# A change to a kernel

A Trainium2 kernel in raw Bass for eight cores. Each change is traced through the code before it is run; then its result is given, and at the end why.

## The inputs

From the reference program:

~~~python
D_MODEL = 1024
BATCH = 1
SEQ = 1024
DEPTH = 1
HEAD_DIM = D_MODEL // 16
ATTN_HEADS = 8
ATTN_KV_HEADS = 2
ATTN_GROUP = ATTN_HEADS // ATTN_KV_HEADS
ATTN_WIDTH = ATTN_HEADS * HEAD_DIM
KV_WIDTH = ATTN_KV_HEADS * HEAD_DIM
WINDOW = 128
BLOCK = 128
ROPE_THETA = 10000.0
POOL_WINDOWS = (2, 4, 8, 16)
POOL_GROUPS = 4
POOL_WIDTH = D_MODEL - ATTN_WIDTH
POOL_CH = POOL_WIDTH // POOL_GROUPS
MIX_WIDTH = ATTN_WIDTH + POOL_WIDTH
IN_WIDTH = ATTN_WIDTH + 2 * KV_WIDTH + POOL_WIDTH
PEER_HEADS = 8
PEER_N_KEYS = 128
PEER_N_EXPERTS = PEER_N_KEYS * PEER_N_KEYS
PEER_TOPK = 16
PEER_QDIM = 256
PEER_HALF = PEER_QDIM // 2
PEER_CHUNK = 128
DEEPNORM_ALPHA = (2.0 * DEPTH) ** 0.25
DEEPNORM_BETA = (8.0 * DEPTH) ** -0.25
LN_EPS = 1e-5
kernel_name = "hybrid_swa_sink_pool_peer_deepnorm_adaln"
_drawn_inputs = setup_inputs
def setup_inputs(seed: int = 0) -> dict:
    key = jax.random.key(seed)
    ks = jax.random.split(key, 20)
    def nrm(k, shape, s):
        return jax.random.normal(k, shape, jnp.float32) * s
    col_scale = jnp.concatenate([
        jnp.ones((ATTN_WIDTH + KV_WIDTH,), jnp.float32),
        jnp.full((KV_WIDTH + POOL_WIDTH,), DEEPNORM_BETA, jnp.float32)])
    return {
        "x": nrm(ks[0], (BATCH, SEQ, D_MODEL), 1.0),
        "c": nrm(ks[1], (BATCH, D_MODEL), 1.0),
        "w_ada": nrm(ks[2], (DEPTH, D_MODEL, 6 * D_MODEL), 0.1 * D_MODEL ** -0.5),
        "b_ada": nrm(ks[3], (DEPTH, 6 * D_MODEL), 0.02),
        "w_in": nrm(ks[4], (DEPTH, D_MODEL, IN_WIDTH), D_MODEL ** -0.5) * col_scale,
        "attn_sinks": nrm(ks[5], (DEPTH, ATTN_HEADS), 1.0),
        "w_pool": nrm(ks[6], (DEPTH, POOL_GROUPS, POOL_CH, POOL_CH), POOL_CH ** -0.5),
        "pool_scale": 1.0 + nrm(ks[7], (DEPTH, POOL_WIDTH), 0.02),
        "w_out": nrm(ks[8], (DEPTH, MIX_WIDTH, D_MODEL), DEEPNORM_BETA * MIX_WIDTH ** -0.5),
        "ln1_g": 1.0 + nrm(ks[9], (DEPTH, D_MODEL), 0.02),
        "ln1_b": nrm(ks[10], (DEPTH, D_MODEL), 0.02),
        "w_pq": nrm(ks[11], (DEPTH, D_MODEL, PEER_HEADS * PEER_QDIM), D_MODEL ** -0.5),
        "peer_k1": nrm(ks[12], (DEPTH, PEER_N_KEYS, PEER_HALF), PEER_HALF ** -0.5),
        "peer_k2": nrm(ks[13], (DEPTH, PEER_N_KEYS, PEER_HALF), PEER_HALF ** -0.5),
        "peer_u": nrm(ks[14], (DEPTH, PEER_N_EXPERTS, D_MODEL), D_MODEL ** -0.5),
        "peer_v": nrm(ks[15], (DEPTH, PEER_N_EXPERTS, D_MODEL), DEEPNORM_BETA),
        "ln2_g": 1.0 + nrm(ks[16], (DEPTH, D_MODEL), 0.02),
        "ln2_b": nrm(ks[17], (DEPTH, D_MODEL), 0.02),
    }
def setup_inputs(seed=0):
    import zlib
    import numpy as np
    out = dict(_drawn_inputs(seed))
    spreads = {}
    factors = {'attn_sinks': 8.0, 'pool_scale': 3.447, 'ln2_g': 2.86, 'ln2_b': 2.874}
    for name, (base, spread) in spreads.items():
        noise = np.random.default_rng([zlib.crc32(name.encode()), seed]).standard_normal(out[name].shape)
        drawn = base * np.exp(spread * noise) if base else spread * noise
        out[name] = __import__('jax').numpy.asarray(drawn.astype(out[name].dtype))
    for name, factor in factors.items():
        out[name] = (out[name] * factor).astype(out[name].dtype)
    return out
~~~

## The kernel

This version passes the check below. Parts that the changes do not touch are left out, as marked.

~~~python
from contextlib import ExitStack
import concourse.bass as bass
from concourse import mybir
ALU = mybir.AluOpType
ACT = mybir.ActivationFunctionType
AX = mybir.AxisListType
F32 = mybir.dt.float32
U32 = mybir.dt.uint32
CORES = 8
P = 128
D = 1024
DC = D // P
NB = 512
HD = 64
HALF = HD // 2
HEADS, KV_HEADS = 8, 2
QW, KVW = HEADS * HD, KV_HEADS * HD
ROTATED = HEADS + KV_HEADS
POOLS = (2, 4, 8, 16)
PG = len(POOLS)
PW = D - QW
QKV_W = QW + 2 * KVW
IN_W = QKV_W + PW
PEER_HEADS, KEYS, TOPK = 8, 128, 16
HALF_Q = 128
STEPS = PEER_HEADS * TOPK
FIRST = 2
ALPHA = 2.0 ** 0.25
EPS = 1e-5
NEG = -1e30
LOWEST = -3.0e38
RECTS = ((0, 2, 16), (2, 5, 5), (5, 8, 2), (8, 16, 1))
CAND = sum((a1 - a0) * w for a0, a1, w in RECTS)
SHIFT1, SCALE1, GATE1, SHIFT2, SCALE2, GATE2 = range(6)
KIND_ORDER = (SCALE1, SHIFT1, GATE1, SCALE2, SHIFT2, GATE2)
PIECE_J = 2
PIECES = DC // PIECE_J
ROWS = ("ln1_g", "ln1_b", "ln2_g", "ln2_b", GATE1, SCALE2, SHIFT2, GATE2)
ROW = {name: n for n, name in enumerate(ROWS)}
C_IDENT = 0
C_COUNT = C_IDENT + P
C_WIDTH = C_COUNT + CAND
M_MASK = 0
M_BAND = M_MASK + 2 * P
M_COS = M_BAND + PG * 2 * P
M_SIN = M_COS + 2 * HALF
M_WIDTH = M_SIN + 2 * HALF
PREV, OWN = 0, 1
OUT_PARTS = (slice(0, 5 * P), slice(5 * P, D))
SLOT = 2 * D
TILE = P // 2
PAIRED = 120
FOLD_AT = PAIRED + 4
HOT = 16
PER_SLOT = 2
HOT_SLOTS = HOT // PER_SLOT
RING = 15
NORM_AT = 105
UP, PICK, DOWN, MOD = "up", "pick", "down", "modulation"
UP_AFTER = (7, 7, 13, 19, 23, 29, 33, 39)
DOWN_AFTER = tuple(k | 1 for k in range(103, 103 + 2 * HOT_SLOTS, 2))
MOD_AFTER = (59, 65, 71, 77)
GATE_AT = MOD_AFTER[-1] + 3
EARLY_ROUTES, SECOND_ROUTE = 2, 3
ROUTE_AFTER = dict(zip(range(EARLY_ROUTES, PEER_HEADS), (8, 16, 24, 32, 40, 48)))
SOFT_AFTER = {21: (2, 3), 37: (4, 5), 52: (6, 7)}
SHARE_AFTER = {23: (2, 3), 39: (4, 5), 54: (6, 7)}
HALVES_AFTER, TURN_AT, SPREAD_FROM = 54, 55, 57
PAIRS_BY_QUERY = {7: 4}
PICKS_BY_QUERY = 2 * sum(PAIRS_BY_QUERY.values())
SOFT_BY_QUERY = {3: 0}
GELU_AT = UP_AFTER[-1] + 3
BATCH, GROUP = 4, 32
BATCHES, GROUPS, PER_GROUP = P // BATCH, P // GROUP, GROUP // BATCH
ROW_BUFS = 6
WEIGHT_LAG = 3
COLD = float(KEYS * KEYS)
def ring_order():
    order = [(UP, n) for n, k in enumerate(UP_AFTER) if k < 0]
    for k in range(STEPS):
        order.append((PICK, k))
        order += [(UP, n) for n, after in enumerate(UP_AFTER) if after == k]
        order += [(DOWN, n) for n, after in enumerate(DOWN_AFTER) if after == k]
        order += [(MOD, n) for n, after in enumerate(MOD_AFTER) if after == k]
    return order
ORDER = ring_order()
TURN = {event: n for n, event in enumerate(ORDER)}
def spread_after(b):
    return SPREAD_FROM + 1 * b // 1
def arrived(turn):
    return 16 * sum({PICK: 1, MOD: 0}.get(ORDER[n][0], PER_SLOT) for n in range(turn % RING, turn + 1, RING))
def on_vector(kind, n):
    return kind in (SCALE1, SHIFT1, GATE1, SCALE2) or (kind == SHIFT2 and n < PIECES - 1)
def pieces_used(kind, n):
    order = [(k, m) for k in KIND_ORDER for m in range(PIECES) if on_vector(k, m) == on_vector(kind, n)]
    return order.index((kind, n)) + 1
class Chain:
    def __init__(self, eng, sem):
        self.eng, self.sem, self.n = eng, sem, 0
    def step(self, ins):
        ins.then_inc(self.sem, 1)
        self.n += 1
    def wait(self):
        self.eng.wait_ge(self.sem, self.n)
    def link(self, ins):
        self.step(ins)
        self.wait()
def build(nc, d):
    with ExitStack() as ctx:
        sb = lambda n, s, t=F32: ctx.enter_context(nc.sbuf_tensor(n, s, t))
        sem = lambda n: ctx.enter_context(nc.semaphore(n))
        spare = sb("spare", [P, SLOT])
        early, win = sb("early", [P, 4 * SLOT]), sb("w_in_then_mix_then_wpq", [P, 5 * SLOT])
# ... lines 114 to 123 left out
        wpq = [s.rearrange("p (j n) -> p j n", j=DC) for s in (*ada_slot[0:3], *in_slot)]
        slots = [ada_slot[3], early[:, 3 * SLOT:4 * SLOT], *out_slot[0:2], spare[:, :], *ada_slot[0:3], *out_slot[2:4], *in_slot]
        hot_w = early[:, 0:HOT * P].rearrange("p (c t) -> p c t", c=HOT)
        uT = early[:, HOT * P:HOT * P + 2 * D].rearrange("p (b j e) -> p b j e", b=2, j=DC)
        one_col = early[:, HOT * P:HOT * P + 2 * GROUP * HOT].rearrange("p (b t c) -> p b t c", b=2, t=GROUP)
        ln2 = early[:, HOT * P:HOT * P + 2 * D].rearrange("p (a n) -> p a n", a=2)
        one_row = early[:, HOT * P + D:3 * SLOT].rearrange("p (b t e) -> p b t e", b=ROW_BUFS, t=BATCH)
        at = [0]
        def mix_buffer(width):
            at[0] += width
            return win[:, at[0] - width:at[0]]
        s_all = mix_buffer(HEADS * 2 * P).rearrange("p (h k) -> p h k", h=HEADS)
        rot_a, rot_b, qk = (mix_buffer((ROTATED + KV_HEADS) * HD) for _ in range(3))
# ... lines 137 to 139 left out
        at[0] = DC * QKV_W
# ... lines 141 to 144 left out
        const, mix_const = sb("const", [P, C_WIDTH]), sb("mix_const", [P, M_WIDTH])
        ident, count = const[:, C_IDENT:C_IDENT + P], const[:, C_COUNT:C_COUNT + CAND]
# ... lines 147 to 150 left out
        x, z, h2 = sb("x", [P, D]), sb("z", [P, D]), sb("h2", [P, D])
        h2T, keysT = sb("h2T", [P, DC, P]), sb("keysT", [P, 2, KEYS])
        sink, small, w_pool, pool_col = sb("sink", [P, HEADS]), sb("small", [P, 5, HEADS]), sb("w_pool", [P, PG, P]), sb("pool_col", [P, PG])
        stats, mv, rstd, power = sb("stats", [P, 2, 2, 6]), sb("mean_var", [P, 2, 2]), sb("rstd", [P, 2, 2]), sb("power", [P, 1])
        peer_qT, score = sb("peer_qT", [P, 2, 2, P]), sb("score", [P, PEER_HEADS, 2, KEYS])
# ... lines 156 to 162 left out
        hid, act_u, weight, diag = sb("hid", [P, STEPS]), sb("act_u", [P, STEPS]), sb("weight", [P, STEPS]), sb("diag", [P, 4, P])
        tile_diag = diag[:, :, :].rearrange("p b (c t) -> p (b c) t", c=2)
# ... lines 165 to 168 left out
        turn_keys, square, key_of_rank, before = (z[:, n * P:(n + 1) * P] for n in range(4))
        junk = z[:, 4 * P:5 * P]
        is_hot = mix_const[:, 0:TOPK * HOT].rearrange("p (k c) -> p k c", k=TOPK)
        shares = mix_const[:, 512:640]
        by_pick = mix_const[:, 640:1024].rearrange("p (a t) -> p a t", a=3)
        half_u, half_f = sb("half_u", [P, 2, P], U32), mix_const[:, 1024:1280].rearrange("p (a k) -> p a k", a=2)
        ident_tile, paired = sb("ident_tile", [P, TILE]), score[:, :, :, :].rearrange("p h a k -> p (h a k)")
        ps = ctx.enter_context(nc.psum_tensor("ps", [P, 8 * NB], F32))
        bank = lambda b, n=1: ps[:, b * NB:(b + n) * NB]
        c_in, head_in, b_in, xT_in, mix_in = sem("c_in"), sem("head_in"), sem("b_in"), sem("xT_in"), sem("mix_in")
        keys_in, w_out_in, out_stored = sem("keys_in"), sem("w_out_in"), sem("out_stored")
        w_qkv_in, w_pin_in = [sem(f"w_qkv_in{n}") for n in range(PIECES)], sem("w_pin_in")
        ada_in = [sem(f"ada_in{n}") for n in range(PIECES)]
        wpq_in = [sem(f"wpq_in{h}") for h in range(PEER_HEADS)]
# ... lines 183 to 194 left out
        y_done, mixb_ready, pv_done, mixa_ready = sem("y_done"), sem("mixb_ready"), sem("pv_done"), sem("mixa_ready")
        gate_done, gate_ready, scale2_done, shift2_done = sem("gate_done"), sem("gate_ready"), sem("scale2_done"), sem("shift2_done")
        out_done, var_ready, rstd_ready, h2_ready = sem("out_done"), sem("var_ready"), sem("rstd_ready"), sem("h2_ready")
        h2_turned, h2T_ready, x1_ready = sem("h2_turned"), sem("h2T_ready"), sem("x1_ready")
        q_done, qT_ready, key_scores_done, score_ready = sem("q_done"), sem("qT_ready"), sem("key_scores_done"), sem("score_ready")
        top_ready, soft_done, route_ready, gates_ready = sem("top_ready"), sem("soft_done"), sem("route_ready"), sem("gates_ready")
        hid_ready, gelu_done, weight_ready, diag_ready = sem("hid_ready"), sem("gelu_done"), sem("weight_ready"), sem("diag_ready")
        spare_clear = sem("spare_clear")
        by_pick_taken = sem("by_pick_taken")
        late_row_copied = sem("late_row_copied")
        gate2_in = [sem(f"gate2_in{n}") for n in range(PIECES)]
        slot_free, out_ready = sem("slot_free"), sem("out_ready")
        square_ready, norms_done, rank_ready, hot_keys_done, up_ready = sem("square_ready"), sem("norms_done"), sem("rank_ready"), sem("hot_keys_done"), sem("up_ready")
        u_turned, uT_ready, hot_hid_done, hot_gelu_done = sem("u_turned"), sem("uT_ready"), sem("hot_hid_done"), sem("hot_gelu_done")
        halves_ready, by_pick_turned, row_ones_ready = sem("halves_ready"), sem("by_pick_turned"), sem("row_ones_ready")
        spread_done, hot_w_ready, down_ready = sem("spread_done"), sem("hot_w_ready"), sem("down_ready")
        tile_ready, paired_copied = sem("tile_ready"), sem("paired_copied")
# ... lines 212 to 214 left out
        def _(sp):
            def load_kind(kind, first=0, end=PIECES):
                for n in range(first, end):
                    if kind != KIND_ORDER[0]:
                        before = KIND_ORDER[KIND_ORDER.index(kind) - 1]
                        sp.wait_ge(ada_by_dve if on_vector(before, n) else ada_by_pe, pieces_used(before, n))
                    sp.dma_start(wada[:, n, :, :], d["w_ada"][kind, n]).then_inc(ada_in[n], 16)
            sp.dma_start(c_col[:, :], d["c"]).then_inc(c_in, 16)
# ... lines 223 to 268 left out
            def root(n):
                pool.wait_ge(var_ready, n + 1)
                nc.gpsimd.tensor_tensor(rstd[:, n, 0:1], rstd[:, n, 1:2], power[:, :], ALU.pow).then_inc(rstd_ready, 1)
# ... lines 272 to 288 left out
            def gather_hot(turn, n, index):
                slot = slot_of(turn)
                for c in range(PER_SLOT):
                    pool.indirect_dma_start(slots[slot][:, c * D:(c + 1) * D], None, by_half,
                                            bass.IndirectOffsetOnAxis(ap=index[:, n * PER_SLOT + c:n * PER_SLOT + c + 1], axis=0),
                                            bounds_check=2 * KEYS * KEYS - 1, oob_is_err=False).then_inc(uv_in[slot], 16)
            def gather_pick(turn, k):
                if k % TOPK in (0, FIRST):
                    pool.wait_ge(route_ready, 2 * (k // TOPK) + (1 if k % TOPK == 0 else 2))
                slot = slot_of(turn)
                if k == STEPS - 1:
                    for part, landed in ((0, uv_in[slot]), (1, last_v_in)):
                        pool.indirect_dma_start(slots[slot][:, part * D:(part + 1) * D], None, by_half,
                                                bass.IndirectOffsetOnAxis(ap=last_u[:, part:part + 1], axis=0),
                                                bounds_check=2 * KEYS * KEYS - 1, oob_is_err=False).then_inc(landed, 16)
                else:
                    pool.indirect_dma_start(slots[slot], None, d["uv"], bass.IndirectOffsetOnAxis(ap=expert_u[:, k:k + 1], axis=0),
                                            bounds_check=KEYS * KEYS - 1, oob_is_err=False).then_inc(uv_in[slot], 16)
# ... lines 307 to 323 left out
        def _(act):
# ... lines 325 to 329 left out
            def norm_row(n):
                act.wait_ge(row_done, n + 1)
                copy(ln1[:, n, :], bank(4 + 2 * n, 2)).then_inc(row_copied, 1)
# ... lines 333 to 342 left out
            act.wait_ge(pool_in_done, 1)
            copy(pin[:, OWN, :], bank(2)).then_inc(pin_ready, 1)
            for r in range(2):
                act.wait_ge(negm_ready, r + 1)
# ... lines 347 to 349 left out
            for r in range(2):
# ... lines 351 to 355 left out
                if r == 0:
                    act.wait_ge(pool_in_done, 2)
                    copy(pin[:, PREV, :], bank(4)).then_inc(pin_ready, 1)
            for n in range(4):
                if n == 2:
                    act.wait_ge(pooled_done, 1)
                    copy(pooledT[:, :], bank(4)).then_inc(pooledT_ready, 1)
                act.wait_ge(pT_done, n + 1)
                copy(pT[:, 4 * n:4 * n + 4, :], bank(2 + n % 2).rearrange("p (j t) -> p j t", t=P)).then_inc(pT_ready, 1)
            act.wait_ge(pv_done, 1)
            copy(mixT[:, 0:4, :], bank(4).rearrange("p (j t) -> p j t", t=P)).then_inc(mixa_ready, 1)
            act.wait_ge(gate_done, 1)
            copy(gate[:, :], bank(6, 2)).then_inc(gate_ready, 1)
            for n in range(2):
                act.wait_ge(h2_turned, n + 1)
                copy(h2T[:, 4 * n:4 * n + 4, :], bank(4 + n).rearrange("p (j t) -> p j t", t=P)).then_inc(h2T_ready, 1)
            def copy_query(h):
                act.wait_ge(q_done, h + 1)
                if h >= 2:
                    act.wait_ge(key_scores_done, h - 1)
                copy(peer_qT[:, h % 2, :, :], bank(2 + h % 2)[:, 0:2 * P].rearrange("p (a t) -> p a t", a=2)).then_inc(qT_ready, 1)
            def copy_score(h):
                act.wait_ge(key_scores_done, h + 1)
                copy(score[:, h, :, :], bank(h % 2)[:, 0:2 * KEYS].rearrange("p (a k) -> p a k", a=2)).then_inc(score_ready, 1)
            def softmax(h):
                act.wait_ge(top_ready, h + 1)
                nc.scalar.activation(soft[:, h, :], soft[:, h, :], ACT.Exp, accum_out=soft_sum[:, h, 0:1]).then_inc(soft_done, 1)
            def weights(k):
                act.wait_ge(hid_ready, k + 1)
                nc.scalar.activation(act_u[:, k:k + 1], hid[:, k:k + 1], ACT.Gelu).then_inc(gelu_done, 1)
                act.wait_ge(gelu_done, k + 1)
                if k % TOPK == 0:
                    act.wait_ge(gates_ready, k // TOPK + 1)
                copy(weight[:, k:k + 1], act_u[:, k:k + 1], gates[:, k:k + 1]).then_inc(weight_ready, 1)
                act.wait_ge(weight_ready, k + 1)
                behind = 8 if k < PAIRED else 4
                if k >= behind:
                    act.wait_ge(slot_free, TURN[PICK, k - behind] + 1)
                if k < PAIRED:
                    copy(tile_diag[:, k % 8, :], ident_tile[:, :], weight[:, k:k + 1]).then_inc(diag_ready, 1)
                else:
                    copy(diag[:, k % 4, :], ident, weight[:, k:k + 1]).then_inc(diag_ready, 1)
            def turned_rows(c):
                act.wait_ge(u_turned, c + 1)
                if c >= 2:
                    act.wait_ge(hot_hid_done, c - 1)
                copy(uT[:, c % 2, :, :], bank(0, 2).rearrange("p (j e) -> p j e", j=DC)).then_inc(uT_ready, 1)
            def late_norm_row(n):
                act.wait_ge(row_done, 3 + n)
                copy(ln2[:, n, :], bank(0, 2)).then_inc(late_row_copied, 1)
            def hot_gelu(g):
                act.wait_ge(hot_hid_done, 4 * g + 4)
                nc.scalar.activation(hot_w[:, 4 * g:4 * g + 4, :], bank(2 + g % 2).rearrange("p (c t) -> p c t", c=4), ACT.Gelu).then_inc(hot_gelu_done, 1)
# ... lines 409 to 411 left out
            for h in range(1, PEER_HEADS):
# ... lines 413 to 417 left out
                for _ in range(2 * PAIRS_BY_QUERY.get(h, 0)):
                    if picks == 0:
                        act.wait_ge(tile_ready, 1)
                    weights(picks)
                    if picks == SECOND_ROUTE:
# ... lines 423 to 426 left out
            for what, n in ORDER:
                if what == UP:
                    for c in range(n * PER_SLOT, (n + 1) * PER_SLOT):
                        turned_rows(c)
                        if c % 4 == 0 and c > 0:
                            hot_gelu(c // 4 - 1)
                elif what == PICK:
                    if n >= PICKS_BY_QUERY:
                        weights(n)
                    if n == GELU_AT:
                        hot_gelu(HOT // 4 - 1)
                    for h in SOFT_AFTER.get(n, ()):
                        softmax(h)
                    if n == GATE_AT:
                        act.wait_ge(gate_done, 2)
                        copy(gate[:, :], bank(0, 2)).then_inc(gate_ready, 1)
                    for m in range(2):
                        if n == NORM_AT + 4 * m + 1:
                            late_norm_row(m)
                    if n == PAIRED + 1:
                        act.wait_ge(slot_free, TURN[PICK, PAIRED - 1] + 1)
                        for half in range(2):
                            copy(paired[:, half * D:(half + 1) * D], bank(4 + 2 * half, 2)).then_inc(paired_copied, 1)
        @block.tensor
        def _(pe):
            mm = nc.tensor.matmul
            def bias_row(b, half, row, start):
                return mm(bank(b + half), pick_row[:, row, :], rows[:, half * NB:(half + 1) * NB], start=start, stop=True)
            def add_piece(b, kind, n, start, stop):
                pe.wait_ge(ada_in[n], 16 * (KIND_ORDER.index(kind) + 1))
                for j in range(PIECE_J):
                    for half in range(2):
                        last = mm(bank(b + half), c_rep[:, n * PIECE_J + j, :], wada[:, n, j, half * NB:(half + 1) * NB],
                                  start=(start and j == 0), stop=(stop and j == PIECE_J - 1))
                last.then_inc(ada_by_pe, 1)
            def summed_rows(b, kind, acc, pieces=PIECES):
                pe.wait_ge(ada_by_dve, pieces_used(kind, pieces - 1))
                for half in range(2):
                    last = mm(bank(b + half), ones[:, :], acc[:, half * NB:(half + 1) * NB], start=(pieces == PIECES), stop=True)
                return last
            pe.wait_ge(set_up, 2)
            pe.wait_ge(rep_ready, 2)
            def norm_row(n):
                for half in range(2):
                    last = bias_row(4 + 2 * n if n < 2 else 0, half, n, True)
                last.then_inc(row_done, 1)
# ... lines 473 to 484 left out
            def project(j0, j1, w, *parts):
                for j in range(j0, j1):
                    for b, block_of, src, width in parts:
                        last = mm(bank(b)[:, 0:width], hT[:, j, block_of * P:(block_of + 1) * P], w[:, j, src:src + width],
                                  start=(j == 0), stop=(j == DC - 1))
                return last
# ... lines 491 to 513 left out
            def turn_probs(n):
                pe.wait_ge(probs_ready, n // 2 + 1)
                if n >= 2:
                    pe.wait_ge(pT_ready, n - 1)
                for i in range(4):
                    hd, b = 2 * n + i // 2, i % 2
                    last = nc.tensor.transpose(bank(2 + n % 2)[:, i * P:(i + 1) * P], s_all[:, hd, b * P:(b + 1) * P], ident)
                last.then_inc(pT_done, 1)
# ... lines 522 to 536 left out
            def project_out(js, start):
                for j in js:
                    for half in range(2):
                        last = mm(bank(half), mixT[:, j, :], w_out[:, j, half * NB:(half + 1) * NB], start=(start and j == js[0]), stop=(not start and j == js[-1]))
                return last
# ... lines 542 to 569 left out
            def queries(h):
                e = h % 2
                pe.wait_ge(wpq_in[h], 16)
                if h == 0:
                    pe.wait_ge(h2T_ready, 2)
                if h >= 2:
                    pe.wait_ge(qT_ready, h - 1)
                for a in range(2):
                    for j in range(DC):
                        last = mm(bank(2 + e)[:, a * P:(a + 1) * P], wpq[h][:, j, a * HALF_Q:(a + 1) * HALF_Q], h2T[:, j, :],
                                  start=(j == 0), stop=(j == DC - 1))
                last.then_inc(q_done, 1)
            def key_scores(h):
                e = h % 2
                pe.wait_ge(qT_ready, h + 1)
                if h >= 2:
                    pe.wait_ge(score_ready, h - 1)
                for a in range(2):
                    last = mm(bank(e)[:, a * KEYS:(a + 1) * KEYS], peer_qT[:, e, a, :], keysT[:, a, :], start=True, stop=True)
                last.then_inc(key_scores_done, 1)
            def add_half(k, half):
                slot = slots[TURN[PICK, k] % RING]
                return mm(bank(2 + half), diag[:, k % 4, :], slot[:, D + half * NB:D + (half + 1) * NB], start=False, stop=(k == STEPS - 1))
            def add_expert(k):
                pe.wait_ge(diag_ready, k + 1)
                add_half(k, 0)
                add_half(k, 1).then_inc(slot_free, 1)
            def add_pair(k):
                pe.wait_ge(diag_ready, k + 2)
                for half in range(2):
                    for c in range(2):
                        slot, cols = slots[TURN[PICK, k + c] % RING], slice(c * TILE, (c + 1) * TILE)
                        for r in range(2):
                            rows_r = slice(r * TILE, (r + 1) * TILE)
                            last = mm(bank(4 + 2 * r + half)[cols, :], tile_diag[rows_r, (k + c) % 8, :], slot[rows_r, D + half * NB:D + (half + 1) * NB],
                                      start=(k == 0), stop=(k == PAIRED - 2))
                        if half == 1:
                            last.then_inc(slot_free, 1)
            def fold_pairs():
                pe.wait_ge(paired_copied, 2)
                for half in range(2):
                    for r in range(2):
                        mm(bank(2 + half)[r * TILE:(r + 1) * TILE, :], ident_tile[:, :], paired[:, r * D + half * NB:r * D + (half + 1) * NB], start=False, stop=False)
            def turn_rows(c):
                turn = TURN[UP, c // PER_SLOT]
                pe.wait_ge(uv_in[turn % RING], arrived(turn))
                if c == 0:
                    pe.wait_ge(score_ready, PEER_HEADS)
                else:
                    pe.wait_ge(uT_ready, c)
                u = slots[turn % RING][:, (c % PER_SLOT) * D:(c % PER_SLOT + 1) * D]
                for j in range(DC):
                    last = nc.tensor.transpose(bank(0, 2)[:, j * P:(j + 1) * P], u[:, j * P:(j + 1) * P], ident)
                last.then_inc(u_turned, 1)
            def hot_hidden(c):
                pe.wait_ge(uT_ready, c + 1)
                if c >= 8 and c % 4 == 0:
                    pe.wait_ge(hot_gelu_done, c // 4 - 1)
                for j in range(DC):
                    last = mm(bank(2 + c // 4 % 2)[:, (c % 4) * P:(c % 4 + 1) * P], uT[:, c % 2, j, :], h2T[:, j, :], start=(j == 0), stop=(j == DC - 1))
                    if c % PER_SLOT == 0 and j == 0:
                        last.then_inc(slot_free, 1)
                last.then_inc(hot_hid_done, 1)
            def turn_by_pick():
                pe.wait_ge(uT_ready, HOT)
                pe.wait_ge(halves_ready, 1)
                for a, src in enumerate((half_f[:, 0, :], half_f[:, 1, :], shares)):
                    last = nc.tensor.transpose(bank(0)[:, a * P:(a + 1) * P], src, ident)
                last.then_inc(by_pick_turned, 1)
            def spread(b):
                g = b * BATCH // GROUP
                pe.wait_ge(row_ones_ready, b + 1)
                if b == 0:
                    pe.wait_ge(hot_gelu_done, HOT // 4)
                if b % PER_GROUP == 0 and g >= 2:
                    pe.wait_ge(hot_w_ready, g - 1)
                for t in range(b * BATCH, (b + 1) * BATCH):
                    last = mm(bank(2 + g % 2)[:, (t % GROUP) * HOT:(t % GROUP + 1) * HOT], one_row[:, b % ROW_BUFS, t % BATCH, :], one_col[:, g % 2, t % GROUP, :],
                              start=True, stop=True)
                last.then_inc(spread_done, 1)
            def add_hot(n):
                turn = TURN[DOWN, n]
                if n == 0:
                    pe.wait_ge(hot_w_ready, GROUPS)
                pe.wait_ge(uv_in[turn % RING], arrived(turn))
                for c in range(n * PER_SLOT, (n + 1) * PER_SLOT):
                    v_rows = slots[turn % RING][:, (c % PER_SLOT) * D:(c % PER_SLOT + 1) * D]
                    for half in range(2):
                        last = mm(bank(2 + half), hot_w[:, c, :], v_rows[:, half * NB:(half + 1) * NB], start=(c == 0), stop=False)
                last.then_inc(slot_free, 1)
            def add_modulation(n):
                turn = TURN[MOD, n]
                if n == 0:
                    pe.wait_ge(by_pick_taken, 1)
                pe.wait_ge(gate2_in[n], 16)
                for j in range(PIECE_J):
                    for half in range(2):
                        last = mm(bank(half), c_rep[:, n * PIECE_J + j, :], slots[turn % RING][:, j * D + half * NB:j * D + (half + 1) * NB],
                                  start=(n == 0 and j == 0), stop=False)
                last.then_inc(slot_free, 1)
                if n == PIECES - 1:
                    bias_row(0, 0, ROW[GATE2], False)
                    bias_row(0, 1, ROW[GATE2], False).then_inc(gate_done, 1)
# ... lines 673 to 685 left out
            for what, n in ORDER[:-2]:
# ... lines 687 to 692 left out
                        hot_hidden(HOT - 1)
                elif what == DOWN:
                    add_hot(n)
                elif what == MOD:
                    add_modulation(n)
                elif PICKS_BY_QUERY <= n < PAIRED and n % 2 == 1:
                    if n == TURN_AT:
                        turn_by_pick()
                    for b in range(BATCHES):
                        if spread_after(b) in (n - 2, n - 1):
                            spread(b)
                    add_pair(n - 1)
                    if n == NORM_AT:
                        pe.wait_ge(gate_ready, 2)
                        norm_row(2)
                    if n == NORM_AT + 4:
                        pe.wait_ge(late_row_copied, 1)
                        norm_row(3)
                elif n >= PAIRED:
                    add_expert(n)
                    if n == FOLD_AT:
                        fold_pairs()
            pe.wait_ge(diag_ready, STEPS - 1)
            add_half(STEPS - 2, 0)
            pe.wait_ge(diag_ready, STEPS)
            pe.wait_ge(last_v_in, 16)
            add_half(STEPS - 1, 0).then_inc(slot_free, 1)
            add_half(STEPS - 2, 1)
            add_half(STEPS - 1, 1).then_inc(slot_free, 1)
        @block.vector
        def _(dve):
            V = nc.vector
            chain = Chain(dve, dve_chain)
            dve.wait_ge(head_in, 32)
            V.tensor_tensor(ident_tile[:, :], ident[:, 0:TILE], ident[:, TILE:P], ALU.add).then_inc(tile_ready, 1)
            for lo in range(0, P, CAND):
                chain.step(V.tensor_scalar(iota_row[:, lo:min(lo + CAND, P)], count[:, 0:min(CAND, P - lo)], float(lo), None, ALU.add))
# ... lines 730 to 784 left out
            def scores_and_max(r):
                hs = slice(4 * r, 4 * r + 4)
                dve.wait_ge(scores_done, r + 1)
                V.scalar_tensor_tensor(s_all[:, hs, :], bank(2 * r, 2).rearrange("p (n k) -> p n k", n=4), HD ** -0.5,
                                       mix_const[:, M_MASK:M_MASK + 2 * P].unsqueeze(1).to_broadcast([P, 4, 2 * P]), ALU.mult, ALU.add).then_inc(s_ready, 1)
                dve.wait_ge(s_ready, r + 1)
                chain.link(V.tensor_reduce(small[:, 0, hs], s_all[:, hs, :], AX.X, ALU.max))
                chain.link(V.tensor_tensor(small[:, 0, hs], small[:, 0, hs], sink[:, hs], ALU.max))
                V.tensor_tensor(small[:, 3, hs], sink[:, hs], small[:, 0, hs], ALU.subtract)
                V.tensor_scalar(small[:, 1, hs], small[:, 0, hs], -1.0, None, ALU.mult).then_inc(negm_ready, 1)
            def denominators(r):
                hs = slice(4 * r, 4 * r + 4)
                dve.wait_ge(exp_done, r + 1)
                chain.link(V.tensor_tensor(small[:, 0, hs], small[:, 2, hs], small[:, 3, hs], ALU.add))
                V.reciprocal(small[:, 4, hs], small[:, 0, hs]).then_inc(rden_ready, 1)
# ... lines 800 to 826 left out
            def norm_root(n):
                chain.wait()
                chain.link(V.bn_aggr(mv[:, n, :], stats[:, n, :, :]))
                V.tensor_scalar_add(rstd[:, n, 1:2], mv[:, n, 1:2], EPS).then_inc(var_ready, 1)
            def centred(dst, n, gain):
                return V.scalar_tensor_tensor(dst, z[:, :], mv[:, n, 0:1], gain, ALU.subtract, ALU.mult)
# ... lines 833 to 875 left out
            def route_picks(h):
# ... lines 877 to 895 left out
                for k in range(TOPK):
                    last = V.scalar_tensor_tensor(picked[:, k, :], count, pos_f[:, k:k + 1], cand_e[:, :], ALU.is_equal, ALU.mult,
                                                  accum_out=expert_f[:, h, k:k + 1])
                    if k == FIRST - 1:
                        chain.link(last)
                        V.tensor_copy(expert_u[:, h * TOPK:h * TOPK + FIRST], expert_f[:, h, 0:FIRST]).then_inc(route_ready, 1)
                chain.link(last)
                if h == PEER_HEADS - 1:
                    for part in range(2):
                        V.tensor_scalar(last_u[:, part:part + 1], expert_f[:, h, TOPK - 1:TOPK], 2.0, float(part), ALU.mult, ALU.add)
                V.tensor_copy(expert_u[:, h * TOPK + FIRST:(h + 1) * TOPK], expert_f[:, h, FIRST:]).then_inc(route_ready, 1)
            def share(h):
                dve.wait_ge(soft_done, h + 1)
                ks = slice(h * TOPK, (h + 1) * TOPK)
                chain.link(V.reciprocal(soft_sum[:, h, 1:2], soft_sum[:, h, 0:1]))
                chain.link(V.tensor_scalar(shares[:, ks], soft[:, h, :], soft_sum[:, h, 1:2], None, ALU.mult))
                V.scalar_tensor_tensor(gates[:, ks], expert_f[:, h, :], COLD, shares[:, ks], ALU.is_lt, ALU.mult).then_inc(gates_ready, 1)
            def hidden(k):
                turn = TURN[PICK, k]
                dve.wait_ge(uv_in[turn % RING], arrived(turn))
                u = slots[turn % RING][:, 0:D]
                V.scalar_tensor_tensor(u, u, 1.0, h2[:, :], ALU.mult, ALU.mult, accum_out=hid[:, k:k + 1]).then_inc(hid_ready, 1)
            def halves():
                dve.wait_ge(route_ready, 2 * PEER_HEADS)
                V.tensor_scalar(half_u[:, 0, :], expert_u[:, :], 7, KEYS - 1, ALU.logical_shift_right, ALU.bitwise_and)
                chain.link(V.tensor_scalar(half_u[:, 1, :], expert_u[:, :], KEYS - 1, None, ALU.bitwise_and))
                V.tensor_copy(half_f[:, :, :], half_u[:, :, :]).then_inc(halves_ready, 1)
            def take_by_pick():
                dve.wait_ge(by_pick_turned, 1)
                dve.wait_ge(hot_hid_done, HOT)
                V.tensor_copy(by_pick[:, :, :], bank(0)[:, 0:3 * P].rearrange("p (a t) -> p a t", a=3)).then_inc(by_pick_taken, 1)
                dve.wait_ge(by_pick_taken, 1)
            def row_ones(b):
                if b >= ROW_BUFS:
                    dve.wait_ge(spread_done, b - ROW_BUFS + 1)
                shape, ts = [P, BATCH, P], slice(b * BATCH, (b + 1) * BATCH)
                V.tensor_tensor(one_row[:, b % ROW_BUFS, :, :], by_pick[:, 0, ts].unsqueeze(2).to_broadcast(shape), iota_row[:, :].unsqueeze(1).to_broadcast(shape),
                                ALU.is_equal).then_inc(row_ones_ready, 1)
            def col_ones(g):
                if g >= 2:
                    dve.wait_ge(spread_done, (g - 1) * PER_GROUP)
                shape, ts = [P, GROUP, HOT], slice(g * GROUP, (g + 1) * GROUP)
                chain.link(V.tensor_tensor(one_col[:, g % 2, :, :], by_pick[:, 1, ts].unsqueeze(2).to_broadcast(shape), hot_key[:, :].unsqueeze(1).to_broadcast(shape),
                                           ALU.is_equal))
                chain.step(V.tensor_tensor(one_col[:, g % 2, :, :], one_col[:, g % 2, :, :], by_pick[:, 2, ts].unsqueeze(2).to_broadcast(shape), ALU.mult))
            def hot_weight(g):
                if g == 0:
                    dve.wait_ge(hot_gelu_done, HOT // 4)
                dve.wait_ge(spread_done, (g + 1) * PER_GROUP)
                w = hot_w[:, :, g * GROUP:(g + 1) * GROUP].rearrange("p c t -> p t c")
                V.tensor_tensor(w, w, bank(2 + g % 2)[:, 0:GROUP * HOT].rearrange("p (t c) -> p t c", t=GROUP), ALU.mult).then_inc(hot_w_ready, 1)
            def rows_to_load():
                dve.wait_ge(hot_w_ready, GROUPS)
                chain.link(V.tensor_reduce(hot_used[:, :], hot_w[:, :, :], AX.X, ALU.max, apply_absolute_value=True))
                chain.link(V.tensor_scalar(hot_used[:, :], hot_used[:, :], 0.0, 2 * COLD, ALU.is_equal, ALU.mult))
                V.tensor_tensor(down_u[:, :], hot_used[:, :], hot_row[:, :], ALU.add).then_inc(down_ready, 1)
            def route(h):
                route_keys(h)
                route_picks(h)
# ... lines 955 to 1023 left out
def kernel(x, c, w_ada, b_ada, w_in, attn_sinks, w_pool, pool_scale, w_out, ln1_g, ln1_b,
# ... lines 1025 to 1028 left out
    def by_chunk(w):
        return np.ascontiguousarray(w.reshape(DC, P, -1).transpose(1, 0, 2))
    def by_piece(w, pieces):
        return np.ascontiguousarray(w.reshape(pieces, DC // pieces, P, -1).transpose(0, 2, 1, 3))
# ... lines 1033 to 1049 left out
    blocks = np.concatenate([np.zeros((P, D), x.dtype), x[0]], axis=0)
    maps = []
    for core in range(CORES):
# ... lines 1053 to 1055 left out
    d = {n: nc.dram_tensor(f"in_{n}_dram", a.shape, mybir.dt.from_np(a.dtype), kind="ExternalInput").ap() for n, a in maps[0].items()}
    d["out"] = nc.dram_tensor("out_dram", (P, D), F32, kind="ExternalOutput").ap()
# ... lines 1058 to 1061 left out
~~~

## The check

Each version is built for the chip and then run in the instruction-level simulator with its race detector on. The run must end, and the outputs must be finite and agree with the reference within bounds. A version can fail by a data race, a semaphore race, a deadlock, NaN or inf, wrong values, a read of memory that it has not written, or a refusal by the build. The simulator fills memory that was never written with NaN and refuses most reads of bytes that still belong to an earlier tile.

## Change 1, to the kernel above

~~~diff
--- before.py
+++ after.py
@@ -70,9 +70,13 @@
 PICKS_BY_QUERY = 2 * sum(PAIRS_BY_QUERY.values())
 SOFT_BY_QUERY = {3: 0}
 GELU_AT = UP_AFTER[-1] + 3
+ORDER_OF = (0, 16, 64, 8)
+HEADS_EACH = PEER_HEADS // len(ORDER_OF)
+H2_AT = (25, 47, 91)
+H2_PICKS = HEADS_EACH * TOPK
 BATCH, GROUP = 4, 32
 BATCHES, GROUPS, PER_GROUP = P // BATCH, P // GROUP, GROUP // BATCH
-ROW_BUFS = 6
+ROW_BUFS = 4
 WEIGHT_LAG = 3
 COLD = float(KEYS * KEYS)
 def ring_order():
@@ -94,6 +98,9 @@
 def pieces_used(kind, n):
     order = [(k, m) for k in KIND_ORDER for m in range(PIECES) if on_vector(k, m) == on_vector(kind, n)]
     return order.index((kind, n)) + 1
+def swapped(tensor, mask):
+    blocks = tensor.rearrange("p (x f y) -> p x f y", f=2, y=mask)
+    return blocks[:, :, 0, :], blocks[:, :, 1, :]
 class Chain:
     def __init__(self, eng, sem):
         self.eng, self.sem, self.n = eng, sem, 0
@@ -127,7 +134,8 @@
         uT = early[:, HOT * P:HOT * P + 2 * D].rearrange("p (b j e) -> p b j e", b=2, j=DC)
         one_col = early[:, HOT * P:HOT * P + 2 * GROUP * HOT].rearrange("p (b t c) -> p b t c", b=2, t=GROUP)
         ln2 = early[:, HOT * P:HOT * P + 2 * D].rearrange("p (a n) -> p a n", a=2)
-        one_row = early[:, HOT * P + D:3 * SLOT].rearrange("p (b t e) -> p b t e", b=ROW_BUFS, t=BATCH)
+        one_row = early[:, HOT * P + 2 * GROUP * HOT:HOT * P + 2 * GROUP * HOT + ROW_BUFS * BATCH * P].rearrange("p (b t e) -> p b t e", b=ROW_BUFS, t=BATCH)
+        h2_other = early[:, 3 * SLOT - D:3 * SLOT]
         at = [0]
         def mix_buffer(width):
             at[0] += width
@@ -173,6 +181,11 @@
         by_pick = mix_const[:, 640:1024].rearrange("p (a t) -> p a t", a=3)
         half_u, half_f = sb("half_u", [P, 2, P], U32), mix_const[:, 1024:1280].rearrange("p (a k) -> p a k", a=2)
         ident_tile, paired = sb("ident_tile", [P, TILE]), score[:, :, :, :].rearrange("p h a k -> p (h a k)")
+        last_order = w_pool[:, 1, :]
+        tile_by = mix_const[:, M_COS:M_COS + 2 * TILE].rearrange("p (n t) -> p n t", n=2)
+        h2_turns = (w_pool[:, 0, :], w_pool[:, 2, :], w_pool[:, 3, :])
+        ident_tiles = (ident_tile[:, :], tile_by[:, 0, :], ident_tile[:, :], tile_by[:, 1, :])
+        h2_of = (h2[:, :], h2_other, h2[:, :], h2_other)
         ps = ctx.enter_context(nc.psum_tensor("ps", [P, 8 * NB], F32))
         bank = lambda b, n=1: ps[:, b * NB:(b + n) * NB]
         c_in, head_in, b_in, xT_in, mix_in = sem("c_in"), sem("head_in"), sem("b_in"), sem("xT_in"), sem("mix_in")
@@ -202,6 +215,7 @@
         spare_clear = sem("spare_clear")
         by_pick_taken = sem("by_pick_taken")
         late_row_copied = sem("late_row_copied")
+        order_ready, h2_turn_done, h2_moved = sem("order_ready"), sem("h2_turn_done"), sem("h2_moved")
         gate2_in = [sem(f"gate2_in{n}") for n in range(PIECES)]
         slot_free, out_ready = sem("slot_free"), sem("out_ready")
         square_ready, norms_done, rank_ready, hot_keys_done, up_ready = sem("square_ready"), sem("norms_done"), sem("rank_ready"), sem("hot_keys_done"), sem("up_ready")
@@ -366,6 +380,20 @@
             copy(mixT[:, 0:4, :], bank(4).rearrange("p (j t) -> p j t", t=P)).then_inc(mixa_ready, 1)
             act.wait_ge(gate_done, 1)
             copy(gate[:, :], bank(6, 2)).then_inc(gate_ready, 1)
+            act.wait_ge(y_done, 1)
+            act.wait_ge(tile_ready, 1)
+            def set_order(dst, src, mask):
+                (to_0, to_1), (from_0, from_1) = swapped(dst, mask), swapped(src, mask)
+                copy(to_0, from_1)
+                copy(to_1, from_0).then_inc(order_ready, 1)
+            set_order(w_pool[:, 0, :], ident, ORDER_OF[1])
+            set_order(w_pool[:, 1, :], ident, ORDER_OF[3])
+            set_order(tile_by[:, 0, :], ident_tile[:, :], ORDER_OF[1])
+            set_order(tile_by[:, 1, :], ident_tile[:, :], ORDER_OF[3])
+            act.wait_ge(order_ready, 2)
+            set_order(w_pool[:, 2, :], w_pool[:, 0, :], ORDER_OF[2])
+            set_order(w_pool[:, 3, :], w_pool[:, 1, :], ORDER_OF[2])
+            act.wait_ge(order_ready, 6)
             for n in range(2):
                 act.wait_ge(h2_turned, n + 1)
                 copy(h2T[:, 4 * n:4 * n + 4, :], bank(4 + n).rearrange("p (j t) -> p j t", t=P)).then_inc(h2T_ready, 1)
@@ -373,7 +401,13 @@
                 act.wait_ge(q_done, h + 1)
                 if h >= 2:
                     act.wait_ge(key_scores_done, h - 1)
-                copy(peer_qT[:, h % 2, :, :], bank(2 + h % 2)[:, 0:2 * P].rearrange("p (a t) -> p a t", a=2)).then_inc(qT_ready, 1)
+                dst, src, mask = peer_qT[:, h % 2, :, :].rearrange("p a t -> p (a t)"), bank(2 + h % 2)[:, 0:2 * P], ORDER_OF[h // HEADS_EACH]
+                if mask:
+                    (to_0, to_1), (from_0, from_1) = swapped(dst, mask), swapped(src, mask)
+                    copy(to_0, from_1)
+                    copy(to_1, from_0).then_inc(qT_ready, 1)
+                else:
+                    copy(dst, src).then_inc(qT_ready, 1)
             def copy_score(h):
                 act.wait_ge(key_scores_done, h + 1)
                 copy(score[:, h, :, :], bank(h % 2)[:, 0:2 * KEYS].rearrange("p (a k) -> p a k", a=2)).then_inc(score_ready, 1)
@@ -392,9 +426,14 @@
                 if k >= behind:
                     act.wait_ge(slot_free, TURN[PICK, k - behind] + 1)
                 if k < PAIRED:
-                    copy(tile_diag[:, k % 8, :], ident_tile[:, :], weight[:, k:k + 1]).then_inc(diag_ready, 1)
+                    copy(tile_diag[:, k % 8, :], ident_tiles[k // H2_PICKS], weight[:, k:k + 1]).then_inc(diag_ready, 1)
                 else:
-                    copy(diag[:, k % 4, :], ident, weight[:, k:k + 1]).then_inc(diag_ready, 1)
+                    copy(diag[:, k % 4, :], last_order, weight[:, k:k + 1]).then_inc(diag_ready, 1)
+            def move_h2(n):
+                act.wait_ge(h2_turn_done, n + 1)
+                if n >= 1:
+                    act.wait_ge(hid_ready, n * H2_PICKS)
+                copy(h2_of[n + 1], bank(0, 2)).then_inc(h2_moved, 1)
             def turned_rows(c):
                 act.wait_ge(u_turned, c + 1)
                 if c >= 2:
@@ -433,6 +472,8 @@
                 elif what == PICK:
                     if n >= PICKS_BY_QUERY:
                         weights(n)
+                    if n - 2 in H2_AT:
+                        move_h2(H2_AT.index(n - 2))
                     if n == GELU_AT:
                         hot_gelu(HOT // 4 - 1)
                     for h in SOFT_AFTER.get(n, ()):
@@ -601,7 +642,8 @@
                         slot, cols = slots[TURN[PICK, k + c] % RING], slice(c * TILE, (c + 1) * TILE)
                         for r in range(2):
                             rows_r = slice(r * TILE, (r + 1) * TILE)
-                            last = mm(bank(4 + 2 * r + half)[cols, :], tile_diag[rows_r, (k + c) % 8, :], slot[rows_r, D + half * NB:D + (half + 1) * NB],
+                            home = r ^ (ORDER_OF[k // H2_PICKS] // TILE)
+                            last = mm(bank(4 + 2 * home + half)[cols, :], tile_diag[rows_r, (k + c) % 8, :], slot[rows_r, D + half * NB:D + (half + 1) * NB],
                                       start=(k == 0), stop=(k == PAIRED - 2))
                         if half == 1:
                             last.then_inc(slot_free, 1)
@@ -610,7 +652,20 @@
                 for half in range(2):
                     for r in range(2):
                         mm(bank(2 + half)[r * TILE:(r + 1) * TILE, :], ident_tile[:, :], paired[:, r * D + half * NB:r * D + (half + 1) * NB], start=False, stop=False)
+            def turn_h2(m, k):
+                pe.wait_ge(order_ready, 6)
+                pe.wait_ge(uT_ready, PER_SLOT * sum(after < k for after in UP_AFTER))
+                if m == len(H2_AT) - 1:
+                    pe.wait_ge(gate_ready, 2)
+                if m >= 1:
+                    pe.wait_ge(h2_moved, m)
+                for half in range(2):
+                    cols = slice(half * NB, (half + 1) * NB)
+                    last = mm(bank(half), h2_turns[m], h2_of[m][:, cols], start=True, stop=True)
+                last.then_inc(h2_turn_done, 1)
             def turn_rows(c):
+                if UP_AFTER[c // PER_SLOT] >= H2_AT[0]:
+                    pe.wait_ge(h2_moved, 1)
                 turn = TURN[UP, c // PER_SLOT]
                 pe.wait_ge(uv_in[turn % RING], arrived(turn))
                 if c == 0:
@@ -632,6 +687,7 @@
                 last.then_inc(hot_hid_done, 1)
             def turn_by_pick():
                 pe.wait_ge(uT_ready, HOT)
+                pe.wait_ge(h2_moved, len(H2_AT) - 1)
                 pe.wait_ge(halves_ready, 1)
                 for a, src in enumerate((half_f[:, 0, :], half_f[:, 1, :], shares)):
                     last = nc.tensor.transpose(bank(0)[:, a * P:(a + 1) * P], src, ident)
@@ -696,6 +752,8 @@
                 elif what == MOD:
                     add_modulation(n)
                 elif PICKS_BY_QUERY <= n < PAIRED and n % 2 == 1:
+                    if n in H2_AT:
+                        turn_h2(H2_AT.index(n), n)
                     if n == TURN_AT:
                         turn_by_pick()
                     for b in range(BATCHES):
@@ -703,7 +761,7 @@
                             spread(b)
                     add_pair(n - 1)
                     if n == NORM_AT:
-                        pe.wait_ge(gate_ready, 2)
+                        pe.wait_ge(h2_moved, len(H2_AT))
                         norm_row(2)
                     if n == NORM_AT + 4:
                         pe.wait_ge(late_row_copied, 1)
@@ -914,7 +972,9 @@
                 turn = TURN[PICK, k]
                 dve.wait_ge(uv_in[turn % RING], arrived(turn))
                 u = slots[turn % RING][:, 0:D]
-                V.scalar_tensor_tensor(u, u, 1.0, h2[:, :], ALU.mult, ALU.mult, accum_out=hid[:, k:k + 1]).then_inc(hid_ready, 1)
+                if k % H2_PICKS == 0 and k:
+                    dve.wait_ge(h2_moved, k // H2_PICKS)
+                V.scalar_tensor_tensor(u, u, 1.0, h2_of[k // H2_PICKS], ALU.mult, ALU.mult, accum_out=hid[:, k:k + 1]).then_inc(hid_ready, 1)
             def halves():
                 dve.wait_ge(route_ready, 2 * PEER_HEADS)
                 V.tensor_scalar(half_u[:, 0, :], expert_u[:, :], 7, KEYS - 1, ALU.logical_shift_right, ALU.bitwise_and)
@@ -923,7 +983,16 @@
             def take_by_pick():
                 dve.wait_ge(by_pick_turned, 1)
                 dve.wait_ge(hot_hid_done, HOT)
-                V.tensor_copy(by_pick[:, :, :], bank(0)[:, 0:3 * P].rearrange("p (a t) -> p a t", a=3)).then_inc(by_pick_taken, 1)
+                flat = mix_const[:, 640:1024]
+                for g, mask in enumerate(ORDER_OF):
+                    rows_g = slice(g * H2_PICKS, (g + 1) * H2_PICKS)
+                    if mask:
+                        (to_0, to_1), (from_0, from_1) = swapped(flat[rows_g, :], mask), swapped(bank(0)[rows_g, 0:3 * P], mask)
+                        V.tensor_copy(to_0, from_1)
+                        last = V.tensor_copy(to_1, from_0)
+                    else:
+                        V.tensor_copy(flat[rows_g, :], bank(0)[rows_g, 0:3 * P])
+                last.then_inc(by_pick_taken, 1)
                 dve.wait_ge(by_pick_taken, 1)
             def row_ones(b):
                 if b >= ROW_BUFS:
~~~

### Trace

1. The hunks, in order.
 - Constants: `ORDER_OF = (0, 16, 64, 8)`, `HEADS_EACH` = 2, `H2_AT`, `H2_PICKS` = 32; `ROW_BUFS` 6 to 4.
 - `swapped` gives two column views for an XOR by `mask`.
 - `one_row` is smaller; `h2_other` takes `early` columns 5120 to 6144.
 - `last_order`, `h2_turns` alias `w_pool`; `tile_by` aliases `mix_const`; `ident_tiles`, `h2_of` select per 32 picks.
 - Semaphores `order_ready`, `h2_turn_done`, `h2_moved`.
 - ACT: `set_order` six times, permuted `copy_query`, new diagonals, `move_h2`.
 - PE: `home` in `add_pair`, `turn_h2` (banks 0 and 1), waits in `turn_rows`, `turn_by_pick` and before `norm_row(2)`.
 - DVE: `hidden` reads `h2_of`; `take_by_pick` unpermutes.

2. Are the permutations consistent? Query columns are XORed inside each 128-token half: 256 columns in blocks of 32, 128 or 16, so no block crosses the half. Row p of heads 2 and 3 then holds token p^16, and scores, experts and gates follow. `h2_turns[0]` is identity XOR 16; `[1]` is that XOR 64, taking order 16 to order 64; `[2]` is XOR 8 then 64, taking order 64 to order 8. `h2_of[g]` therefore holds the matching rows.

3. Does each pick return to its own token? For picks 32 to 63 `tile_by[:, 0, :]` puts weight p at column (p%64)^16. For 64 to 95 `ident_tile` keeps the column and `home = r ^ 1` sends rows 0–63 to banks 6 and 7. For 96 to 119 `tile_by[:, 1, :]` XORs by 8, and from 120 `last_order` does so over 128 columns. `start=(k == 0)` meets order 0, where both column tiles of all four banks are begun. The sums are right.

4. Do hot experts agree? `turn_by_pick` turns rows into columns, so partition k has columns in the order of group k//32. `take_by_pick` copies 32 partitions per group, from starts 0, 32, 64 and 96, and swaps columns over 384 = 3 × 128. Hot hidden values use the unpermuted `h2T`. The orders meet again.

5. Do the `early` ranges overlap? `hot_w` is 0–2048, `uT` 2048–4096, `one_col` 2048–3072, `one_row` 3072 + 4·4·128 = 5120, `h2_other` 5120–6144, and the ring slot starts at 6144. `uT` meets `one_row` and `one_col`, which follow `turn_by_pick`'s `uT_ready` 16 as before. No overlap with `h2_other`. Any earlier attention-phase tenant of 5120–6144 is in left-out lines; the first write there now comes at pick 27 rather than about 57.

6. Can the `w_pool` and cosine columns be overwritten then? `act.wait_ge(y_done, 1)` precedes the writes; the increment itself is in a left-out line, but its name belongs to the pooled product that reads `w_pool`. `tile_by` is `mix_const` 1280–1408, exactly the cosine and sine columns. ACT has passed `pv_done`, which needs scores built from the rotated keys. `half_f` ends at 1280. `tile_ready` covers `ident_tile`. For the second round, sets 0 and 1 raise `order_ready` to 2 and only then are `w_pool` 0 and 1 read; the first half-copy of each set lies ahead of the incrementing one on a queue the Trainium skill (ScalarE among the strict FIFO engines, PSUM page) gives as FIFO.

7. First trip of `turn_h2`, n = 25. `UP_AFTER` entries below 25 are 7, 7, 13, 19, 23, so it waits `uT_ready` 10: ACT has read rows 0–9 out of banks 0 and 1. ACT's copy of row 9 needs `hot_hid_done` 8, from work before pick 25, so no cycle shows; the loop lines that place `hot_hidden` are partly left out. ACT moves after `weights(27)`; the next row turn, UP 5 after pick 29, waits `h2_moved` 1. `hidden(32)` waits the same value, while `weights(27)` needs only hid 28. No cycle.

8. Middle trip, n = 47: `uT_ready` 16 and `h2_moved` 1. ACT moves after `weights(49)`, waiting `hid_ready` 32, so readers 0–31 of `h2` are finished, and `h2_turn_done` 2 covers PE's read by trip 0. `hidden(64)` waits `h2_moved` 2. `turn_by_pick` at 55 also waits 2 before writing bank 0; modulation follows `by_pick_taken`.

9. Last trip, n = 91: `gate_ready` 2 is ACT's copy at pick 80, after MOD at 77, so banks 0 and 1 are drained. Move 2 writes `h2_other` after `hid_ready` 64 and `h2_turn_done` 3, past trip 1's read. `norm_row(2)` at 105 waits `h2_moved` 3, which replaces and implies the old gate wait.

10. Can four `one_row` buffers deadlock? `row_ones(b)` needs `spread(b-4)`. For b = 4 that is `spread(0)` at n = 59, behind `add_pair(56)`, needing diagonals through 57. For b = 31, `spread(27)` is at n = 85, behind picks up to 83. If DVE places `row_ones(b)` near pick 57+b, it has already given those hidden values. That placement is left out, but a margin of about four picks remains.

11. Does `take_by_pick` order its own unsignalled copies before `row_ones`? The signal is on the last copy of group 3. `halves` uses the same form, an unsignalled write followed by a linked one, and the DVE queue is FIFO with a drain per operation. Groups 0 to 2 and the first half of 3 precede the last copy. Operands: one PSUM input each, fp32, legal.

12. Does `home` raise a row-tile collision? The Trainium skill (PSUM page) warns that two TensorE writes from different row tiles into one bank and quadrant collide if concurrent. From `add_pair(62)` to `add_pair(64)` eight full-row `spread` matmuls stand between. From 94 to 96 nothing does: rows 64–127 last write bank 5, partitions 64–127, in pick 95, and rows 0–63 write it in half 1, c 1 of pair 96. Between these, array tile (r 1, c 1) runs its half 0 matmul of pair 96. That one cannot stream until the pick 95 matmul has left that tile, and the skill (tensor engine page) says matmuls start and end in program order. Inside one pair r 0 and r 1 always hold different banks. So the two writes do not stream together, although no semaphore says so; a detector that demands one could object.

13. Weighing: orders, ranges, bank hand-overs and counts close. The riskiest new access is `bank(4 + 2 * home + half)` at k = 96, closed by matmul program order and the intervening same-tile matmul; next is `h2_other`, closed by `h2_moved` and `hid_ready`. The forecast is a pass, with a race report as the main remaining risk.

Verdict before the run: it passes the check (chance of passing: 76 in 100).

### Result

The version failed with a data race.

~~~text
PsumBankConflict: PSUM bank conflict (core 0): PE WRITE(ps) and the earlier PE WRITE(ps) both use PSUM bank 6, partitions 0-31, and nothing orders them: the earlier instruction is PE instruction #847 and engine PE is only synchronized with PE instructions through #829. PSUM collision: two Tensor Engine matmuls from different row tiles (stationary operands at SBUF partitions 64 and 0, tiling mode 64x64) write the same PSUM bank quadrant (partitions 0-63 and 0-63) without ordering. The PE array runs different row tiles of one tiling mode concurrently; on trn2 this is NRT error 1004 (PSUM_COLLISION) at 4 or more fp32 columns per matmul and silently wrong sums at 1-2 columns.
Prior Instruction I-2937 :  PE Matmult out=[dt.float32@ps_set+3072:[[4096, 64], [1, 512]]] in=[dt.float32@w_in_then_mix_then_wpq_set+658432:[[10240, 64], [1, 512]], dt.float32@diag_set+33152:[[512, 64], [1, 64]]] start_tensor_calc=False stop_tensor_calc=False tile_size=(64, 64) tile_position=(64, 0) 
Current Instruction I-2955 :  PE Matmult wait:S[diag_ready]>=66 out=[dt.float32@ps_set+3072:[[4096, 64], [1, 512]]] in=[dt.float32@w_in_then_mix_then_wpq_set+7168:[[10240, 64], [1, 512]], dt.float32@diag_set:[[512, 64], [1, 64]]] start_tensor_calc=False stop_tensor_calc=False tile_size=(64, 64) tile_position=(0, 0) 
~~~

## Trying a fix

Step 12 names this fault. I-2937 is pick 62's r = 1 matmul, I-2955 pick 64's r = 0 matmul, both half 0, c 0, into bank 6. The `spread` matmuls between give no semaphore order. The `home` line needs a completion wait at picks 64 and 96.

~~~diff
--- before.py
+++ after.py
@@ -638,4 +638,6 @@
             def add_pair(k):
                 pe.wait_ge(diag_ready, k + 2)
+                if k and ORDER_OF[k // H2_PICKS] // TILE != ORDER_OF[(k - 1) // H2_PICKS] // TILE:
+                    pe.wait_ge(slot_free, TURN[PICK, k - 1] + 1)
                 for half in range(2):
                     for c in range(2):
~~~

The condition holds only at k = 64 and k = 96. Each wait counts the increment on the last matmul of the previous pair, so all earlier tile writes are complete. The increments lie ahead of the wait on PE, which excludes a cycle if every earlier turn gives its one `slot_free`, as ACT's waits already assume. Left-out readers of `h2` and the unrun picks after 64 could still hide a second fault. Chance of passing: 85 in 100.

The patched version passed the check.

The run confirms that the added wait removes the report and that no second fault follows in the check; the patched version was not run on a chip. The patch cures the fault: PE now waits for the completed last matmul of the previous pair at both switches, k = 64 and k = 96. The permutations stay, and no other printed place needs the wait.

## Why change 1 failed

The deciding rule is on the Trainium skill's PSUM page: software must synchronise writes by different row tiles of one tiling mode into one bank and quadrant. Before the change `bank(4 + 2 * r + half)` gave each bank one row tile, so no such wait was needed. Unordered overlap harms a chip (error 1004 or wrong sums). Whether these two writes, with `spread` matmuls between them, would overlap there was not run.

The trace in hindsight. Step 12 met the right hazard and closed it wrongly. It let the `spread` matmuls, and for k = 96 what step 13 sums up as "matmul program order and the intervening same-tile matmul", stand in for a wait, though it noted that "no semaphore says so". Printed code would have shown the gap: `add_pair` waits only for `diag_ready`, whose producer `weights(65)` waits for pick 57, and `spread(7)` proves through `row_ones(7)` only `spread(3)` complete, so pair 62 stays unproved.

Step 13 was wrong that the "bank hand-overs" close, and it ranked k = 96 as the riskiest access, while the run stopped at the earlier switch. The patched version waits at both.

Step 11 leaned on "a drain per operation" and on `halves` having the same form. The VectorE page says the drain makes no same-engine read-after-write safe; what stands before `row_ones` here is the wait on the last copy. The patched version keeps those unsignalled copies; their safety on a chip is not run.

To carry over. PE program order and intervening matmuls do not serve as that wait.
